# A change to a kernel

A Trainium2 kernel in raw Bass for eight cores. Each change is traced through the code before it is run; then its result is given, and at the end why.

## The inputs

From the reference program:

~~~python
D_MODEL = 1024
BATCH = 1
SEQ = 16384
DEPTH = 1
DEC_BATCH = 8
DEC_SEQ = 32
PAST_LEN = 4096
CHUNK = 64
MIX_WIDTH = D_MODEL
CONV_WIDTH = MIX_WIDTH // 2
CONV_HEADS = 8
CONV_K = 3
CONV_HIST = CONV_K - 1
POOL_WIDTH = MIX_WIDTH - CONV_WIDTH
POOL_WINDOWS = (2, 4, 8, 16)
POOL_GROUPS = len(POOL_WINDOWS)
POOL_GROUP = POOL_WIDTH // POOL_GROUPS
POOL_HIST = max(POOL_WINDOWS) - 1
IN_COLS = 3 * CONV_WIDTH + POOL_WIDTH
D_FF = 4 * D_MODEL
PLE_DIM = 256
EPS = 1e-6
kernel_name = "hybrid_conv_pool_streaming_encoder_step"
def setup_inputs(seed: int = 0) -> dict:
    key = jax.random.key(seed)
    ks = jax.random.split(key, 24)
    f32 = jnp.float32
    nrm = lambda k, s, sc: jax.random.normal(k, s, f32) * sc
    gain = lambda k, s: 1.0 + 0.05 * jax.random.normal(k, s, f32)
    return {
        "x_prompt": nrm(ks[0], (BATCH, SEQ, D_MODEL), 1.0),
        "x_sample": nrm(ks[1], (DEC_BATCH, DEC_SEQ, D_MODEL), 1.0),
        "state_conv": nrm(ks[2], (DEPTH, DEC_BATCH, CONV_HIST, CONV_WIDTH), 1.0),
        "state_pool": nrm(ks[3], (DEPTH, DEC_BATCH, POOL_HIST, POOL_WIDTH), 1.0),
        "p_prompt": nrm(ks[4], (DEPTH, BATCH, SEQ, PLE_DIM), 1.0),
        "p_sample": nrm(ks[5], (DEPTH, DEC_BATCH, DEC_SEQ, PLE_DIM), 1.0),
        "g_mix": gain(ks[6], (DEPTH, D_MODEL)),
        "w_in": nrm(ks[7], (DEPTH, D_MODEL, IN_COLS), D_MODEL ** -0.5),
        "w_conv": nrm(ks[8], (DEPTH, CONV_K, CONV_WIDTH), CONV_K ** -0.5),
        "w_pool": nrm(ks[9], (DEPTH, POOL_GROUPS, POOL_GROUP, POOL_GROUP), POOL_GROUP ** -0.5),
        "pool_scale": gain(ks[10], (DEPTH, POOL_WIDTH)),
        "w_out": nrm(ks[11], (DEPTH, MIX_WIDTH, D_MODEL), MIX_WIDTH ** -0.5),
        "g_mlp": gain(ks[12], (DEPTH, D_MODEL)),
        "w_up": nrm(ks[13], (DEPTH, D_MODEL, D_FF), D_MODEL ** -0.5),
        "w_down": nrm(ks[14], (DEPTH, D_FF, D_MODEL), D_FF ** -0.5),
        "g_ple": gain(ks[15], (DEPTH, D_MODEL)),
        "w_ple": nrm(ks[16], (DEPTH, PLE_DIM, D_MODEL), PLE_DIM ** -0.5),
        "w_ple_gate": nrm(ks[17], (DEPTH, D_MODEL, D_MODEL), D_MODEL ** -0.5),
        "g_final": gain(ks[18], (D_MODEL,)),
    }
~~~

## The kernel

This version passes the check below. Parts that the changes do not touch are left out, as marked.

~~~python
import numpy as np
import concourse.bass as bass
import concourse.mybir as mybir
from concourse.bass_utils import run_bass_kernel_spmd
F32 = mybir.dt.float32
BF16 = mybir.dt.bfloat16
AF = mybir.ActivationFunctionType
ALU = mybir.AluOpType
NCORES = 8
D = 1024
KD = 8
NPT = 2048
NSAMP = 32
NTOK = NPT + NSAMP
NHALO = 16
NT = 5
TN = NTOK // NT
TW0 = TN + NHALO
LASTP = TN - NSAMP
DFF = 4096
NB = 8
FB = DFF // NB
# ... lines 23 to 29 stand in the diff
CHUNK_OF = {zc: (i // 2, i % 2) for i, zc in enumerate(ZORDER)}
NCST = 16 + 64 + 68 + 32
class Node:
    __slots__ = ("i", "engs", "fns", "cost", "preds", "succs", "dma", "flight", "sem", "late", "eng", "val", "table",
                 "store", "left", "ready")
class Prog:
# ... lines 36 to 38 left out
        self.nodes = []
# ... lines 40 to 45 left out
    def _new_sem(self, name):
        cm = self.nc.semaphore(name)
# ... lines 48 to 54 left out
        lo, hi = off, off + nbytes
# ... lines 56 to 60 left out
        assert key not in self.where, key
        self.where[key] = (lo, hi)
        self.near[key] = mine
    def _note(self, engs, fns, cost, reads, writes):
        n = Node()
        n.i, n.engs, n.fns, n.cost = len(self.nodes), engs, fns, cost
        n.preds, n.succs, n.dma, n.flight, n.sem, n.table, n.store = set(), [], False, 0.0, None, None, False
# ... lines 68 to 83 left out
    def op(self, engs, fns, cost, reads=(), writes=(), table=None):
        if not isinstance(engs, tuple):
            engs = (engs,)
        if not isinstance(fns, (list, tuple)):
            fns = [fns]
        n = self._note(engs, list(fns), cost if isinstance(cost, tuple) else (cost,) * len(engs), reads, writes)
        n.table = table
        return n
    def dma(self, queue, fn, kb, reads=(), writes=(), store=False, after=()):
        n = self._note((queue,), [fn], (0.7,), reads, writes)
        n.preds.update(after)
        n.dma, n.flight, n.store = True, kb / 330.0, store
        n.sem = self._new_sem("d%d" % n.i)
        return n
    def schedule(self):
        nodes = self.nodes
        for n in nodes:
# ... lines 101 to 112 stand in the diff
                late = min(late, m.late - (m.cost[0] + m.flight + (2.0 if m.dma else 0.1)))
            n.late = late
        for n in nodes:
# ... lines 116 to 122 left out
        place = {q: 0 for q in fixed}
# ... lines 124 to 130 left out
        wire, table = 0.0, None
        order = {e: [] for e in self.ENGS}
        self.est = {}
# ... lines 134 to 179 left out
    def emit(self, block):
# ... lines 181 to 188 left out
        def run(e):
            def body(h):
                seen = {}
                for n in self.order[e]:
# ... lines 193 to 206 left out
                    last.then_inc(n.sem, 16 if n.dma else 1)
# ... lines 208 to 217 left out
class Bump:
    def __init__(self, base, limit):
        self.p = base
        self.limit = limit
    def take(self, nbytes):
        nbytes = (nbytes + 63) // 64 * 64
        o = self.p
        self.p += nbytes
        assert self.p <= self.limit, ("SBUF arena overflow", self.p, self.limit)
        return o
def c_act(n):
# ... lines 229 to 234 stand in the diff
    return 0.12 + 0.0022 * n
def c_pools(n):
    return 0.10 + 0.00105 * n
def c_pe(n):
    return 0.0025 + n / 2400.0
def build_program(debug=False):
    nc = bass.Bass("TRN2", target_bir_lowering=False)
    def din(name, shape):
        return nc.dram_tensor(name, list(shape), F32, kind="ExternalInput").ap()
# ... lines 244 to 250 stand in the diff
    w_ple = din("w_ple", (128, 2048)); w_gate = din("w_gate", (128, 8192))
    w_pool = din("w_pool", (128, 512))
    yt = dout("yt", (NT, 128, KD * TN))
# ... lines 254 to 256 left out
    ps_cms = [nc.psum_tensor("ps%d" % i, [128, 512], F32) for i in range(8)]
    PS = [cm.__enter__() for cm in ps_cms]
    pg = Prog(nc)
    def vf32(off, n):
        return arena[:, off // 4: off // 4 + n]
    def vbf(off, n):
        return arena[:, off // 4: off // 4 + n // 2].bitcast(BF16)
    bankrot = [0]
    def nextbank():
        b = bankrot[0] % 8
        bankrot[0] += 1
        return b
    per = Bump(0, ARENA_BYTES)
    W = [TW0] + [TN] * (NT - 1)
    X = []
    for t in range(NT):
        o = per.take(KD * W[t] * 4)
# ... lines 274 to 285 stand in the diff
    sthist = cst[:, 80:148].rearrange("p (c n) -> p c n", c=4)
    gcol = cst[:, 148:180].rearrange("p (g k) -> p g k", g=4)
    o = per.take(512); ones = vf32(o, 128); pg.place(("ones",), o, 512)
    o = per.take(64); epsb = vf32(o, 16); pg.place(("epsb",), o, 64)
# ... lines 290 to 298 stand in the diff
        pg.place(("wout", h), wout_o + h * 8192, 8192)
    win_o = per.take(32768)
    win = vbf(win_o, 16384).rearrange("p (h k n) -> p h k n", h=8, k=KD)
# ... lines 302 to 305 left out
    MIX = []
    mix_o = r.p
    for w in range(2):
        o = r.take(KD * TN * 2)
        MIX.append(vbf(o, KD * TN).rearrange("p (k n) -> p k n", k=KD))
# ... lines 311 to 319 stand in the diff
        c = Ctx()
        c.tag = tag
        c.n = n
        c.off = {}
# ... lines 324 to 329 left out
        c.U = piece("U", 4, n + 15)
        c.hcv = piece("hcv", 4, n + 2)
        c.vS = piece("vS", 2, n + 2)
        c.acc = piece("acc", 2, n)
        c.S = piece("S", 2, n + 15)
        c.dT = piece("dT", 4, n, 2)
# ... lines 336 to 338 left out
    CP = make_ctx("p", TN)
    CS = make_ctx("s", NSAMP)
    up_o = [win_o, win_o + 16384]
    UPB = [vbf(q, 4096).rearrange("p (k n) -> p k n", k=KD) for q in up_o]
    DNB = [vbf(q + 8192, 4096).rearrange("p (k n) -> p k n", k=4) for q in up_o]
    for i in range(2):
# ... lines 345 to 390 stand in the diff
                    m //= 2
                    pg.op(adders, lambda e, m=m, base=base: e.tensor_tensor(out=SQA[:, base:base + m], in0=SQA[:, base:base + m],
                                                                            in1=SQA[:, base + m:base + 2 * m], op=ALU.add),
# ... lines 394 to 396 left out
            while parts > 1:
                for i in range(parts // 2):
                    a, b = i * 2 * step, i * 2 * step + step
                    ka, kb = ("sq", 0, a // (2 * TW0)), ("sq", 0, b // (2 * TW0))
                    pg.op(adders, lambda e, a=a, b=b: e.tensor_tensor(out=SQA[:, a:a + n], in0=SQA[:, a:a + n],
                                                                      in1=SQA[:, b:b + n], op=ALU.add),
# ... lines 403 to 519 stand in the diff
        pg.op("pe", [lambda e, C=C, n=n, mo=(0 if C is CP else LASTP): e.matmul(PS[b][:, mo:mo + n], lhsT=wpl[:, c, :], rhs=C.dT[:, c, 0:n],
                                                                               start=True, stop=True) for C, _, n, _ in ss],
              c_pe(TN), reads=[("wpl",)] + [("dT", C.tag, c) for C, _, _, _ in ss], writes=[("ps", b)])
        pg.op("act", lambda e: e.activation(out=MIX[t % 2][:, 4 + c, :], in_=PS[b][:, 0:TN], func=AF.Copy, scale=ccol[:, 12 + c:13 + c]),
              c_act(TN), reads=[("ps", b), ("cst",)], writes=[("mix", t % 2, 4 + c)])
# ... lines 525 to 527 left out
    def ogroup(t, d):
        b = nextbank()
        order = (4, 5, 6, 7, 0, 1, 2, 3)
        pg.op("pe", [lambda e, k=k, ki=ki: e.matmul(PS[b][:, 0:TN], lhsT=wout[:, d // 4, k, (d % 4) * 128:(d % 4) * 128 + 128],
                                                    rhs=MIX[t % 2][:, k, :], start=(ki == 0), stop=(ki == 7))
                     for ki, k in enumerate(order)], KD * c_pe(TN),
              reads=[("mix", t % 2, k) for k in range(KD)] + [("wout", d // 4)], writes=[("ps", b)])
        addback(t, d, b)
    def state_out(C, n, dst):
        T = C.tag
# ... lines 538 to 541 left out
        pg.dma("sp", lambda e: e.dma_start(out=dst.rearrange("p (c n) -> p c n", c=4), in_=C.so), 34, reads=[("so", T)], store=True)
    def load_w2(j):
        pg.dma("pool", lambda e: e.dma_start(out=UPB[j % 2], in_=w_up[j].rearrange("p (k n) -> p k n", k=KD)), 2048, writes=[("up", j % 2)])
# ... lines 545 to 643 stand in the diff
    load_w2(0)
    load_w2(1)
    fw = [0]
    def up(j, t):
# ... lines 648 to 652 left out
    def down(jw, t, mid=()):
        mid = dict(mid)
        for d in range(KD):
# ... lines 656 to 675 stand in the diff
    down([a3], 3)
    for j in range(1, NB - 2):
        for t in range(NT):
            a = up(j, t)
            down([prev[0]], prev[1])
            if t == 0:
# ... lines 682 to 724 stand in the diff
    with nc.Block() as block:
        pg.emit(block)
    pg.close()
# ... lines 728 to 731 left out
def _cst(core, w_conv, pool_scale, sconv, spool, gains):
# ... lines 733 to 738 left out
    hist = np.concatenate([sconv, spool], axis=0).reshape(17, 4, 128)
# ... lines 740 to 742 left out
def _rows(w, k):
    return np.ascontiguousarray(w.reshape(k, 128, -1).transpose(1, 0, 2).reshape(128, -1))
def kernel(x_prompt, x_sample, state_conv, state_pool, p_prompt, p_sample, g_mix, w_in, w_conv,
# ... lines 746 to 751 left out
    shared = {
# ... lines 753 to 760 left out
    for c in range(NCORES):
        m = dict(shared)
        halo = xpr[c * NPT - NHALO:c * NPT] if c > 0 else np.zeros((NHALO, D), np.float32)
# ... lines 764 to 770 stand in the diff
    res = run_bass_kernel_spmd(nc, in_maps, core_ids=list(range(NCORES)))
    rs = res.results
    ys = [np.asarray(rs[c]["yt"]).reshape(NT, 128, KD, TN).transpose(0, 3, 2, 1).reshape(NTOK, D) for c in range(NCORES)]
# ... lines 774 to 777 left out
    last = state(rs[NCORES - 1]["st_p"])
# ... lines 779 to 781 left out
~~~

## The check

Each version is built for the chip and then run in the instruction-level simulator with its race detector on. The run must end, and the outputs must be finite and agree with the reference within bounds. A version can fail by a data race, a semaphore race, a deadlock, NaN or inf, wrong values, a read of memory that it has not written, or a refusal by the build. The simulator fills memory that was never written with NaN and refuses most reads of bytes that still belong to an earlier tile. The race detector takes semaphore waits and drains, with what follows from them, as order. Queue order serves between TensorE's matmuls and transposes, except in the row-tile case below; on another engine it does not order a compute instruction's write after an earlier compute instruction's read, whatever the distance. It also counts as data races, when nothing orders them, two engines on one PSUM bank and 32-partition quadrant, reads included; two matmuls from different row tiles of one tiling mode into one bank and quadrant; and two Pool instructions in which different Q7 cores both read or both write the same 16 partitions, the cores being counted from each operand's start partition. A wait on an engine's compute instruction covers its earlier compute instructions. Most reads of SBUF or PSUM bytes last written under another tensor's name are refused, padding included.

## Change 1, to the kernel above

~~~diff
--- before.py
+++ after.py
@@ -23,7 +23,7 @@
 EPS = 1e-6
 WINDOWS = (2, 4, 8, 16)
 ARENA_BYTES = 212736
-ZORDER = [("v", 0), ("v", 1), ("c", 0), ("c", 1), ("b", 0), ("b", 1), ("u", 0), ("u", 1), ("u", 2), ("u", 3),
+ZORDER = [("u", 0), ("u", 1), ("u", 2), ("u", 3), ("v", 0), ("v", 1), ("c", 0), ("c", 1), ("b", 0), ("b", 1),
           ("v", 2), ("v", 3), ("c", 2), ("c", 3), ("b", 2), ("b", 3)]
 ZBASE = {"b": 0, "c": 512, "v": 1024, "u": 1536}
 CHUNK_COLS = tuple(ZBASE[kind] + 128 * c for kind, c in ZORDER[::2])
@@ -101,12 +101,17 @@
             n.preds = sorted(n.preds, key=lambda m: m.i)
             for m in n.preds:
                 m.succs.append(n)
-        t = 10.0
-        at = {}
+        at, t = {}, 10.0
         for n in nodes:
             if n.engs == ("pe",):
                 t += n.cost[0]
                 at[n.i] = t
+        for _ in range(3):
+            self._pass(at, t)
+            at = {n.i: self.est[n.i][1] for n in nodes if n.engs == ("pe",)}
+            t = max(at.values())
+    def _pass(self, at, t):
+        nodes = self.nodes
         for n in reversed(nodes):
             late = at.get(n.i, t + 20.0)
             for m in n.succs:
@@ -229,6 +234,10 @@
     return 0.12 + 0.00094 * n
 def c_dve(n):
     return 0.15 + 0.00105 * n
+def c_acts(n):
+    return 0.20 + 0.00097 * n
+def c_dves(n):
+    return 0.15 + 0.0013 * n
 def c_dve2(n):
     return 0.10 + 0.00125 * n
 def c_pool(n):
@@ -244,7 +253,7 @@
     def dout(name, shape):
         return nc.dram_tensor(name, list(shape), F32, kind="ExternalOutput").ap()
     xt0 = din("xt0", (128, KD * TW0)); xt = din("xt", (NT - 1, 128, KD * TN))
-    ppt = din("ppt", (128, 2 * NTOK))
+    ppt = din("ppt", (NT, 128, 2 * TN))
     cstd = din("cst", (128, NCST))
     w_in = din("w_in", (8, 128, 2048)); w_out = din("w_out", (2, 128, 4096))
     w_up = din("w_up", (NB, 128, 4096)); w_down = din("w_down", (NB, 128, 4096))
@@ -274,12 +283,9 @@
         X.append(vf32(o, KD * W[t]).rearrange("p (k n) -> p k n", k=KD))
         for k in range(KD):
             pg.place(("x", t, k), o + k * W[t] * 4, W[t] * 4)
-    Hw, H_o = [], []
-    for t in range(NT):
-        o = per.take(KD * W[t] * 2)
-        Hw.append(vbf(o, KD * W[t]).rearrange("p (k n) -> p k n", k=KD))
-        for k in range(KD):
-            pg.place(("H", t, k), o + k * W[t] * 2, W[t] * 2)
+    HBUF, H_o = [], []
+    for i in range(3):
+        H_o.append(per.take(KD * TW0 * 2))
     o = per.take(NCST * 4); cst = vf32(o, NCST); pg.place(("cst",), o, NCST * 4)
     ccol = cst[:, 0:16]
     invc = cst[:, 16:80].rearrange("p (g n) -> p g n", g=4)
@@ -290,9 +296,14 @@
     o = per.take(KD * TW0 * 4); SQA = vf32(o, KD * TW0)
     for q in range(4):
         pg.place(("sq", 0, q), o + q * 2 * TW0 * 4, 2 * TW0 * 4)
+    for k in range(KD):
+        pg.place(("sqk", k), o + k * TW0 * 4, TW0 * 4)
     RT = []
-    for i in range(2):
+    for i in range(4):
         o = per.take(TW0 * 4); RT.append(vf32(o, TW0)); pg.place(("rt", i), o, TW0 * 4)
+    RM = []
+    for t in range(NT):
+        o = per.take(TN * 4); RM.append(vf32(o, TN)); pg.place(("rm", t), o, TN * 4)
     wout_o = per.take(16384)
     wout = vbf(wout_o, 8192).rearrange("p (h k n) -> p h k n", h=2, k=KD)
     for h in range(2):
@@ -311,9 +322,6 @@
         for k in range(KD):
             pg.place(("mix", w, k), o + k * TN * 2, TN * 2)
     o = r.take(1024); wpl = vbf(o, 512).rearrange("p (g n) -> p g n", g=4); pg.place(("wpl",), o, 1024)
-    XG = []
-    for q in range(3):
-        XG.append(vf32(mix_o + q * TW0 * 4, TW0)); pg.place(("xg", q), mix_o + q * TW0 * 4, TW0 * 4)
     class Ctx:
         pass
     def make_ctx(tag, n):
@@ -345,46 +353,63 @@
         pg.place(("up", i), up_o[i], 8192)
         pg.place(("dn", i), up_o[i] + 8192, 8192)
     wgate = vbf(wout_o, 8192).rearrange("p (k n) -> p k n", k=KD); pg.place(("wgate",), wout_o, 16384)
-    FT, RTMP, SG, PTMP = [], [], [], []
-    NF_SLOTS = 4
-    for w in range(NF_SLOTS):
+    FT, TMP = [], []
+    NFT, NTMP = 4, 6
+    for w in range(NFT):
         o = mix_o + ((w + 2) % 4) * 4 * TN * 2
         FT.append(vbf(o, 4 * TN).rearrange("p (k n) -> p k n", k=4))
         for k in range(4):
             pg.place(("fT", w, k), o + k * TN * 2, TN * 2)
-    q = Bump(CP.off["hcv"], CP.off["vS"])
-    for s in range(3):
-        o = q.take(TN * 4); RTMP.append(vf32(o, TN)); pg.place(("rtmp", s), o, TN * 4)
-    q = Bump(mix_o + 2 * KD * TN * 2, CP.off["hcv"])
+    H_o.append(CP.off["U"])
+    H_o.append(CP.off["U"] + KD * TN * 2)
+    for i in range(5):
+        w = TW0 if i < 3 else TN
+        HBUF.append(vbf(H_o[i], KD * w).rearrange("p (k n) -> p k n", k=KD))
+        for k in range(KD):
+            pg.place(("H", i, k), H_o[i] + k * w * 2, w * 2)
+    q = Bump(H_o[4] + KD * TN * 2, ARENA_BYTES)
+    for s in range(NTMP):
+        o = q.take(TN * 4); TMP.append(vf32(o, TN)); pg.place(("tmp", s), o, TN * 4)
     o = q.take(4096); wple = vbf(o, 2048).rearrange("p (k n) -> p k n", k=2); pg.place(("wple",), o, 4096)
+    PT = []
     for s in range(2):
-        o = q.take(TN * 4); SG.append(vf32(o, TN)); pg.place(("sg", s), o, TN * 4)
-    q = Bump(CP.off["vS"], ARENA_BYTES)
-    o = q.take(2 * NTOK * 2); pT = vbf(o, 2 * NTOK).rearrange("p (k n) -> p k n", k=2); pg.place(("pT",), o, 2 * NTOK * 2)
-    for s in range(3):
-        o = q.take(TN * 4); PTMP.append(vf32(o, TN)); pg.place(("ptmp", s), o, TN * 4)
+        o = q.take(2 * TN * 2); PT.append(vbf(o, 2 * TN).rearrange("p (k n) -> p k n", k=2)); pg.place(("pT", s), o, 2 * TN * 2)
+    HA = (0, 1, 0, 1, 0)
+    HB = (2, 1, 0, 3, 4)
     def xs(t, k, full=False):
         return X[t][:, k, :] if full or t else X[0][:, k, NHALO:TW0]
-    def hs(t, k, full=False):
-        return Hw[t][:, k, :] if full or t else Hw[0][:, k, NHALO:TW0]
+    def hs(t, k):
+        return HBUF[HB[t]][:, k, 0:TN]
     rtrot = [0]
     class Norm:
         def __init__(self, t, stage):
             self.t, self.g, self.full = t, stage, stage == 0
             self.n = W[t] if self.full else TN
+        def xg(self):
+            t, g, n = self.t, self.g, self.n
+            i = (HA if self.full else HB)[t]
+            for k in range(KD):
+                pg.op("act", lambda e, k=k: e.activation(out=HBUF[i][:, k, 0:n], in_=xs(t, k, self.full), func=AF.Copy,
+                                                         scale=gcol[:, g, k:k + 1]),
+                      c_acts(n), reads=[("x", t, k), ("cst",)], writes=[("H", i, k)])
         def pre(self, quarters=False, fast=False):
             t, n = self.t, self.n
             per_piece = 2 if quarters else 4
             adders = ("dve",) if fast else ("pool", "dve")
             def cost(m):
-                return c_dve(m) if fast else (c_pool(m), c_dve(m))
+                return c_dves(m) if fast else (c_pool(m), c_dves(m))
             xv = X[t] if self.full or t else X[0][:, :, NHALO:TW0]
             for p in range(KD // per_piece):
                 base = p * per_piece * TW0
                 out = SQA[:, base:base + per_piece * n].rearrange("p (k n) -> p k n", k=per_piece)
                 keys = [("sq", 0, (p * per_piece) // 2 + i) for i in range(per_piece // 2)]
-                pg.op("act", lambda e, out=out, p=p: e.activation(out=out, in_=xv[:, p * per_piece:(p + 1) * per_piece, :],
-                                                                 func=AF.Square), c_act(per_piece * n),
+                src = xv[:, p * per_piece:(p + 1) * per_piece, :]
+                def square(e, out=out, src=src):
+                    if e is nc.vector:
+                        return e.tensor_tensor(out=out, in0=src, in1=src, op=ALU.mult)
+                    return e.activation(out=out, in_=src, func=AF.Square)
+                pg.op(("act", "dve") if quarters else "act", square,
+                      (c_act(per_piece * n), c_dves(per_piece * n)) if quarters else c_act(per_piece * n),
                       reads=[("x", t, p * per_piece + i) for i in range(per_piece)], writes=keys)
                 m = per_piece * n
                 while m > n:
@@ -403,117 +428,147 @@
                           cost(n), reads=[ka, kb], writes=[ka])
                 parts //= 2
                 step *= 2
+        def tail(self):
+            t, n, b = self.t, self.n, nextbank()
+            i = rtrot[0] % 4
+            rtrot[0] += 1
+            rt, rk = self.rt, self.rk = RT[i][:, 0:n], ("rt", i)
+            at = lambda k: SQA[:, k * TW0:k * TW0 + n]
+            key = lambda k: ("sq", 0, k // 2)
+            for k in range(KD):
+                def square(e, k=k):
+                    if e is nc.vector:
+                        return e.tensor_tensor(out=at(k), in0=xs(t, k), in1=xs(t, k), op=ALU.mult)
+                    return e.activation(out=at(k), in_=xs(t, k), func=AF.Square)
+                pg.op(("act", "dve"), square, (c_act(n), c_dves(n)), reads=[("x", t, k)], writes=[("sqk", k)])
+                if 1 <= k <= 5:
+                    pg.op("dve", lambda e, k=k: e.tensor_tensor(out=at(0), in0=at(0), in1=at(k), op=ALU.add), c_dves(n),
+                          reads=[("sqk", 0), ("sqk", k)], writes=[("sqk", 0)])
+            for i, k in enumerate((0, 6, 7)):
+                pg.op("pe", lambda e, i=i, k=k: e.matmul(PS[b][:, 0:n], lhsT=ones, rhs=at(k), start=(i == 0), stop=(i == 2)), 4 * c_pe(n),
+                      reads=[("ones",), ("sqk", k)], writes=[("ps", b)])
+            pg.op("act", lambda e: e.activation(out=rt[:, 0:1], in_=epsb[:, 0:1], func=AF.Sqrt), 0.2,
+                  reads=[("tmp", i) for i in range(NTMP)], writes=[rk], table="sqrt")
+            pg.op("act", lambda e: e.activation(out=rt, in_=PS[b][:, 0:n], func=AF.Sqrt, bias=epsb[:, 0:1], scale=1.0 / D),
+                  c_acts(n), reads=[("ps", b), ("epsb",)], writes=[rk], table="sqrt")
+            pg.op("dve", lambda e: e.reciprocal(out=rt, in_=rt), 0.05 + 0.0065 * n, reads=[rk], writes=[rk])
         def S(self):
-            n, b, i = self.n, nextbank(), rtrot[0] % 2
-            rtrot[0] += 1
-            self.i = i
-            rt = RT[i][:, 0:n]
+            n, b = self.n, nextbank()
+            if self.g == 1:
+                self.rt, self.rk = RM[self.t], ("rm", self.t)
+            else:
+                i = rtrot[0] % 4
+                rtrot[0] += 1
+                self.rt, self.rk = RT[i][:, 0:n], ("rt", i)
+            rt, rk = self.rt, self.rk
             pg.op("pe", lambda e: e.matmul(PS[b][:, 0:n], lhsT=ones, rhs=SQA[:, 0:n], start=True, stop=True), 4 * c_pe(n),
                   reads=[("ones",), ("sq", 0, 0)], writes=[("ps", b)])
             pg.op("act", lambda e: e.activation(out=rt, in_=PS[b][:, 0:n], func=AF.Sqrt, bias=epsb[:, 0:1], scale=1.0 / D),
-                  c_act(n), reads=[("ps", b), ("epsb",)], writes=[("rt", i)], table="sqrt")
-            pg.op("dve", lambda e: e.reciprocal(out=rt, in_=rt), 0.1 + 0.006 * n, reads=[("rt", i)], writes=[("rt", i)])
-        def h(self, fast=False):
+                  c_acts(n), reads=[("ps", b), ("epsb",)], writes=[rk], table="sqrt")
+            pg.op("dve", lambda e: e.reciprocal(out=rt, in_=rt), 0.05 + 0.0065 * n, reads=[rk], writes=[rk])
+            if self.full:
+                i = rtrot[0] % 4
+                rtrot[0] += 1
+                r2, r2k = RT[i][:, 0:n], ("rt", i)
+                self.r2, self.r2k = r2, r2k
+                pg.op("act", lambda e: e.activation(out=r2, in_=rt, func=AF.Square), c_act(n), reads=[rk], writes=[r2k])
+        def y(self, shared=()):
             t, g, n = self.t, self.g, self.n
             for k in range(KD):
-                if fast and k in (3, 5, 7):
-                    q = k // 2 - 1
-                    pg.op("act", lambda e, k=k, q=q: e.activation(out=XG[q], in_=xs(t, k, self.full), func=AF.Copy, scale=gcol[:, g, k:k + 1]),
-                          c_act(n), reads=[("x", t, k), ("cst",)], writes=[("xg", q)])
-                    pg.op("pool", lambda e, k=k, q=q: e.tensor_tensor(out=hs(t, k, self.full), in0=XG[q], in1=RT[self.i][:, 0:n], op=ALU.mult),
-                          c_pool(n), reads=[("xg", q), ("rt", self.i)], writes=[("H", t, k)])
-                    continue
-                pg.op("dve", lambda e, k=k: e.scalar_tensor_tensor(out=hs(t, k, self.full), in0=xs(t, k, self.full),
-                                                                   scalar=gcol[:, g, k:k + 1], in1=RT[self.i][:, 0:n],
-                                                                   op0=ALU.mult, op1=ALU.mult),
-                      c_dve2(n), reads=[("x", t, k), ("rt", self.i), ("cst",)], writes=[("H", t, k)])
-        def y(self):
-            t, g, n = self.t, self.g, self.n
-            for k in range(KD):
-                pg.op("dve", lambda e, k=k: e.scalar_tensor_tensor(out=xs(t, k), in0=xs(t, k), scalar=gcol[:, g, k:k + 1],
-                                                                   in1=RT[self.i][:, 0:n], op0=ALU.mult, op1=ALU.mult),
-                      c_dve2(n), reads=[("x", t, k), ("rt", self.i), ("cst",)], writes=[("x", t, k)])
+                if k in shared:
+                    pg.op("act", lambda e, k=k: e.activation(out=xs(t, k), in_=xs(t, k), func=AF.Copy, scale=gcol[:, g, k:k + 1]),
+                          c_acts(n), reads=[("x", t, k), ("cst",)], writes=[("x", t, k)])
+                    pg.op("pool", lambda e, k=k: e.tensor_tensor(out=xs(t, k), in0=xs(t, k), in1=self.rt, op=ALU.mult),
+                          c_pool(n), reads=[("x", t, k), self.rk], writes=[("x", t, k)])
+                else:
+                    pg.op("dve", lambda e, k=k: e.scalar_tensor_tensor(out=xs(t, k), in0=xs(t, k), scalar=gcol[:, g, k:k + 1],
+                                                                       in1=self.rt, op0=ALU.mult, op1=ALU.mult),
+                          c_dve2(n), reads=[("x", t, k), self.rk, ("cst",)], writes=[("x", t, k)])
                 if k % 2 == 1:
                     src = X[t][:, k - 1:k + 1, NHALO:TW0] if t == 0 else X[t][:, k - 1:k + 1, :]
                     pg.dma("sp", lambda e, k=k, src=src: e.dma_start(
                         out=yt[t][:, (k - 1) * TN:(k + 1) * TN].rearrange("p (k n) -> p k n", k=2), in_=src), 2 * TN / 2.0,
                         reads=[("x", t, k - 1), ("x", t, k)], store=True)
-        def all(self, **kw):
+        def sums(self, **kw):
             self.pre(**kw)
             self.S()
-            self.h(**{a: kw[a] for a in kw if a == "fast"})
     def segs(t):
         if t == 0:
             return [(CP, 0, TN, NHALO)]
         if t < NT - 1:
             return [(CP, 0, TN, 0)]
         return [(CP, 0, LASTP, 0), (CS, LASTP, NSAMP, 0)]
-    def zgroup(t, kind, c, split=False):
-        b, (ch, half), zn = nextbank(), CHUNK_OF[(kind, c)], W[t]
-        fns = [lambda e, k=k: e.matmul(PS[b][:, 0:zn], lhsT=win[:, ch, k, half * 128:half * 128 + 128], rhs=Hw[t][:, k, :],
+    def zmm(t, kind, c, split=False):
+        b, (ch, half), zn, hi = nextbank(), CHUNK_OF[(kind, c)], W[t], HA[t]
+        fns = [lambda e, k=k: e.matmul(PS[b][:, 0:zn], lhsT=win[:, ch, k, half * 128:half * 128 + 128], rhs=HBUF[hi][:, k, 0:zn],
                                        start=(k == 0), stop=(k == 7)) for k in range(KD)]
         if split:
             for k in range(KD):
-                pg.op("pe", fns[k], c_pe(zn), reads=[("win", ch), ("H", t, k)], writes=[("ps", b)])
+                pg.op("pe", fns[k], c_pe(zn), reads=[("win", ch), ("H", hi, k)], writes=[("ps", b)])
         else:
-            pg.op("pe", fns, KD * c_pe(zn), reads=[("win", ch)] + [("H", t, k) for k in range(KD)], writes=[("ps", b)])
-        slot = c % 2
-        for C, p0, n, hist in segs(t):
-            T = C.tag
-            mo = 0 if C is CP else LASTP
-            z0 = p0 + hist
-            if kind == "u":
-                lead = 15 if hist else 0
-                pg.op("act", lambda e, C=C, n=n, z0=z0, lead=lead: e.activation(out=C.U[:, c, 15 - lead:15 + n], in_=PS[b][:, z0 - lead:z0 + n], func=AF.Copy),
-                      c_act(n), reads=[("ps", b)], writes=[("U", T, c)])
-                src, skey, L = C.U[:, c, :], ("U", T, c), n + 15
-                for lev in range(c + 1):
-                    sh = 1 << lev
-                    lo = 15 if lev == c else (1 << (lev + 1)) - 1
-                    dst = C.S[:, lev % 2, :]
-                    pg.op("pool", lambda e, dst=dst, src=src, lo=lo, sh=sh, L=L: e.tensor_tensor(
-                        out=dst[:, lo:L], in0=src[:, lo:L], in1=src[:, lo - sh:L - sh], op=ALU.add), c_pool(n),
-                        reads=[skey], writes=[("S", T, lev % 2)])
-                    src, skey = dst, ("S", T, lev % 2)
-                sums, oth = src[:, 15:15 + n], 1 - (c % 2)
-                tmpd = C.S[:, oth, 15:15 + n]
-                pg.op("pool", lambda e, tmpd=tmpd, sums=sums: e.tensor_scalar(out=tmpd, in0=sums, scalar1=1.0 / WINDOWS[c], scalar2=0.0,
-                                                                              op0=ALU.mult, op1=ALU.add), c_pools(n),
-                      reads=[skey], writes=[("S", T, oth)])
-                if hist:
-                    pg.op("pool", lambda e, tmpd=tmpd, sums=sums: e.tensor_tensor(out=tmpd[:, 0:16], in0=sums[:, 0:16], in1=invc[:, c, :],
-                                                                                  op=ALU.mult), 0.2,
-                          reads=[skey, ("cst",), ("S", T, oth)], writes=[("S", T, oth)])
-                pg.op("pool", lambda e, tmpd=tmpd, C=C, n=n: e.tensor_tensor(out=C.dT[:, c, 0:n], in0=tmpd, in1=C.U[:, c, 15:15 + n],
-                                                                             op=ALU.subtract), c_pool(n),
-                      reads=[("S", T, oth), ("U", T, c)], writes=[("dT", T, c)])
-            elif kind == "v":
-                lead = 2 if hist else 0
-                pg.op("act", lambda e, C=C, n=n, z0=z0, lead=lead: e.activation(out=C.vS[:, slot, 2 - lead:2 + n], in_=PS[b][:, z0 - lead:z0 + n], func=AF.Copy),
-                      c_act(n), reads=[("ps", b)], writes=[("vS", T, slot)])
-            elif kind == "c":
-                lead = 2 if hist else 0
-                pg.op("dve", lambda e, C=C, n=n, z0=z0, lead=lead: e.tensor_tensor(
-                    out=C.hcv[:, c, 2 - lead:2 + n], in0=PS[b][:, z0 - lead:z0 + n], in1=C.vS[:, slot, 2 - lead:2 + n], op=ALU.mult),
-                    c_dve(n), reads=[("ps", b), ("vS", T, slot)], writes=[("hcv", T, c)])
-                pg.op("dve", lambda e, C=C, n=n: e.tensor_scalar(out=C.acc[:, slot, 0:n], in0=C.hcv[:, c, 0:n], scalar1=ccol[:, c:c + 1],
-                                                                 scalar2=None, op0=ALU.mult), 0.1 + 0.0008 * n,
-                      reads=[("hcv", T, c), ("cst",)], writes=[("acc", T, slot)])
-                for tap in (1, 2):
-                    pg.op("dve", lambda e, tap=tap, C=C, n=n: e.scalar_tensor_tensor(
-                        out=C.acc[:, slot, 0:n], in0=C.hcv[:, c, tap:tap + n], scalar=ccol[:, 4 * tap + c:4 * tap + c + 1],
-                        in1=C.acc[:, slot, 0:n], op0=ALU.mult, op1=ALU.add), c_dve2(n),
-                        reads=[("hcv", T, c), ("cst",), ("acc", T, slot)], writes=[("acc", T, slot)])
-            else:
-                pg.op("dve", lambda e, C=C, n=n, z0=z0, mo=mo: e.tensor_tensor(
-                    out=MIX[t % 2][:, c, mo:mo + n], in0=PS[b][:, z0:z0 + n], in1=C.acc[:, slot, 0:n], op=ALU.mult), c_dve(n),
-                    reads=[("ps", b), ("acc", T, slot)], writes=[("mix", t % 2, c)])
+            pg.op("pe", fns, KD * c_pe(zn), reads=[("win", ch)] + [("H", hi, k) for k in range(KD)], writes=[("ps", b)])
+        return b
+    def zev(t, kind, c, b):
+        for seg in segs(t):
+            zevac(t, kind, c, b, c % 2, N1[t], *seg)
         if kind == "u" and t < NT - 1:
-            pg.op("pool", lambda e: e.tensor_copy(out=CP.U[:, c, 0:15], in_=CP.U[:, c, TN:TN + 15]), 0.2,
+            pg.op("pool", lambda e: e.tensor_copy(out=CP.U[:, c, 0:15], in_=CP.U[:, c, TN:TN + 15]), 0.3,
                   reads=[("U", "p", c)], writes=[("U", "p", c)])
         if kind == "c" and t < NT - 1:
             pg.op("dve", lambda e: e.tensor_copy(out=CP.hcv[:, c, 0:2], in_=CP.hcv[:, c, TN:TN + 2]), 0.1,
                   reads=[("hcv", "p", c)], writes=[("hcv", "p", c)])
+    def zevac(t, kind, c, b, slot, N, C, p0, n, hist):
+        T = C.tag
+        mo = 0 if C is CP else LASTP
+        z0 = p0 + hist
+        if kind == "u":
+            lead = 15 if hist else 0
+            pg.op("dve", lambda e: e.tensor_tensor(out=C.U[:, c, 15 - lead:15 + n], in0=PS[b][:, z0 - lead:z0 + n],
+                                                   in1=N.rt[:, z0 - lead:z0 + n], op=ALU.mult),
+                  c_dve(n), reads=[("ps", b), N.rk], writes=[("U", T, c)])
+            src, skey, L = C.U[:, c, :], ("U", T, c), n + 15
+            for lev in range(c + 1):
+                sh = 1 << lev
+                lo = 15 if lev == c else (1 << (lev + 1)) - 1
+                dst = C.S[:, lev % 2, :]
+                pg.op("pool", lambda e, dst=dst, src=src, lo=lo, sh=sh: e.tensor_tensor(
+                    out=dst[:, lo:L], in0=src[:, lo:L], in1=src[:, lo - sh:L - sh], op=ALU.add), c_pool(n),
+                    reads=[skey], writes=[("S", T, lev % 2)])
+                src, skey = dst, ("S", T, lev % 2)
+            sums, oth = src[:, 15:15 + n], 1 - (c % 2)
+            pg.op("dve", lambda e: e.scalar_tensor_tensor(out=C.dT[:, c, 0:n], in0=sums, scalar=1.0 / WINDOWS[c],
+                                                          in1=C.U[:, c, 15:15 + n], op0=ALU.mult, op1=ALU.subtract),
+                  c_dve2(n), reads=[skey, ("U", T, c)], writes=[("dT", T, c)])
+            if hist:
+                tmp = C.S[:, oth, 15:31]
+                pg.op("pool", lambda e: e.tensor_tensor(out=tmp, in0=sums[:, 0:16], in1=invc[:, c, :], op=ALU.mult), 0.25,
+                      reads=[skey, ("cst",)], writes=[("S", T, oth)])
+                pg.op("pool", lambda e: e.tensor_tensor(out=C.dT[:, c, 0:16], in0=tmp, in1=C.U[:, c, 15:31], op=ALU.subtract), 0.25,
+                      reads=[("S", T, oth), ("U", T, c)], writes=[("dT", T, c)])
+        elif kind == "v":
+            lead = 2 if hist else 0
+            pg.op("dve", lambda e: e.tensor_tensor(out=C.vS[:, slot, 2 - lead:2 + n], in0=PS[b][:, z0 - lead:z0 + n],
+                                                   in1=N.r2[:, z0 - lead:z0 + n], op=ALU.mult),
+                  c_dve(n), reads=[("ps", b), N.r2k], writes=[("vS", T, slot)])
+        elif kind == "c":
+            lead = 2 if hist else 0
+            pg.op("dve", lambda e: e.tensor_tensor(
+                out=C.hcv[:, c, 2 - lead:2 + n], in0=PS[b][:, z0 - lead:z0 + n], in1=C.vS[:, slot, 2 - lead:2 + n], op=ALU.mult),
+                c_dve(n), reads=[("ps", b), ("vS", T, slot)], writes=[("hcv", T, c)])
+            pg.op("act", lambda e: e.activation(out=C.acc[:, slot, 0:n], in_=C.hcv[:, c, 0:n], func=AF.Copy, scale=ccol[:, c:c + 1]),
+                  c_acts(n), reads=[("hcv", T, c), ("cst",)], writes=[("acc", T, slot)])
+            for tap in (1, 2):
+                pg.op("dve", lambda e, tap=tap: e.scalar_tensor_tensor(
+                    out=C.acc[:, slot, 0:n], in0=C.hcv[:, c, tap:tap + n], scalar=ccol[:, 4 * tap + c:4 * tap + c + 1],
+                    in1=C.acc[:, slot, 0:n], op0=ALU.mult, op1=ALU.add), c_dve2(n),
+                    reads=[("hcv", T, c), ("cst",), ("acc", T, slot)], writes=[("acc", T, slot)])
+            pg.op(("dve", "pool"), lambda e: e.tensor_tensor(out=C.acc[:, slot, 0:n], in0=C.acc[:, slot, 0:n], in1=N.rt[:, z0:z0 + n],
+                                                             op=ALU.mult), (c_dves(n), c_pool(n)),
+                  reads=[("acc", T, slot), N.rk], writes=[("acc", T, slot)])
+        else:
+            pg.op("dve", lambda e: e.tensor_tensor(
+                out=MIX[t % 2][:, c, mo:mo + n], in0=PS[b][:, z0:z0 + n], in1=C.acc[:, slot, 0:n], op=ALU.mult), c_dve(n),
+                reads=[("ps", b), ("acc", T, slot)], writes=[("mix", t % 2, c)])
     def pmgroup(t, c):
         b = nextbank()
         ss = segs(t)
@@ -545,99 +600,119 @@
         pg.dma("pool", lambda e: e.dma_start(out=DNB[j % 2], in_=w_down[j].rearrange("p (k n) -> p k n", k=4)), 2048, writes=[("dn", j % 2)])
     rrot = [0]
     def ugroup(j, t, w, c):
-        b, rs = nextbank(), rrot[0] % 3
+        b, rs, hi = nextbank(), rrot[0] % NTMP, HB[t]
         rrot[0] += 1
         pg.op("pe", [lambda e, k=k: e.matmul(PS[b][:, 0:TN], lhsT=UPB[j % 2][:, k, c * 128:(c + 1) * 128], rhs=hs(t, k),
                                              start=(k == 0), stop=(k == 7)) for k in range(KD)], KD * c_pe(TN),
-              reads=[("up", j % 2)] + [("H", t, k) for k in range(KD)], writes=[("ps", b)])
-        pg.op("act", lambda e: e.activation(out=RTMP[rs], in_=PS[b][:, 0:TN], func=AF.Relu), c_act(TN),
-              reads=[("ps", b)], writes=[("rtmp", rs)])
-        pg.op(("dve", "pool"), lambda e: e.tensor_tensor(out=FT[w % NF_SLOTS][:, c, :], in0=RTMP[rs], in1=RTMP[rs], op=ALU.mult),
-              (c_dve(TN), c_pool(TN)), reads=[("rtmp", rs)], writes=[("fT", w % NF_SLOTS, c)])
+              reads=[("up", j % 2)] + [("H", hi, k) for k in range(KD)], writes=[("ps", b)])
+        pg.op("dve", lambda e: e.scalar_tensor_tensor(out=TMP[rs], in0=PS[b][:, 0:TN], scalar=0.0, in1=RM[t], op0=ALU.max, op1=ALU.mult),
+              c_dve(TN), reads=[("ps", b), ("rm", t)], writes=[("tmp", rs)])
+        pg.op("act", lambda e: e.activation(out=FT[w % NFT][:, c, :], in_=TMP[rs], func=AF.Square), c_act(TN),
+              reads=[("tmp", rs)], writes=[("fT", w % NFT, c)])
     def dgroup(jw, t, d):
         b = nextbank()
         prs = [(j, w, k) for j, w in jw for k in range(4)]
         pg.op("pe", [lambda e, i=i, j=j, w=w, k=k: e.matmul(PS[b][:, 0:TN], lhsT=DNB[j % 2][:, k, d * 128:(d + 1) * 128],
-                                                            rhs=FT[w % NF_SLOTS][:, k, :], start=(i == 0), stop=(i == len(prs) - 1))
+                                                            rhs=FT[w % NFT][:, k, :], start=(i == 0), stop=(i == len(prs) - 1))
                      for i, (j, w, k) in enumerate(prs)], len(prs) * c_pe(TN),
-              reads=[("fT", w % NF_SLOTS, k) for _, w, k in prs] + [("dn", j % 2) for j, _ in jw], writes=[("ps", b)])
+              reads=[("fT", w % NFT, k) for _, w, k in prs] + [("dn", j % 2) for j, _ in jw], writes=[("ps", b)])
         addback(t, d, b)
-    grot = [0]
-    def cgroup(t, d):
-        q, qs = grot[0] % 3, grot[0] % 2
-        grot[0] += 1
-        bp, bg = nextbank(), nextbank()
-        pg.op("pe", [lambda e, k=k: e.matmul(PS[bp][:, 0:TN], lhsT=wple[:, k, d * 128:(d + 1) * 128], rhs=pT[:, k, t * TN:(t + 1) * TN],
+    def cmm(t, d):
+        hi, bp, bg = HB[t], nextbank(), nextbank()
+        pg.op("pe", [lambda e, k=k: e.matmul(PS[bp][:, 0:TN], lhsT=wple[:, k, d * 128:(d + 1) * 128], rhs=PT[t % 2][:, k, :],
                                              start=(k == 0), stop=(k == 1)) for k in range(2)], 2 * c_pe(TN),
-              reads=[("pT",), ("wple",)], writes=[("ps", bp)])
+              reads=[("pT", t % 2), ("wple",)], writes=[("ps", bp)])
         pg.op("pe", [lambda e, k=k: e.matmul(PS[bg][:, 0:TN], lhsT=wgate[:, k, d * 128:(d + 1) * 128], rhs=hs(t, k),
                                              start=(k == 0), stop=(k == 7)) for k in range(KD)], KD * c_pe(TN),
-              reads=[("H", t, k) for k in range(KD)] + [("wgate",)], writes=[("ps", bg)])
-        pg.op("act", lambda e: e.activation(out=SG[qs], in_=PS[bg][:, 0:TN], func=AF.Sigmoid), c_act(TN),
-              reads=[("ps", bg)], writes=[("sg", qs)], table="sigmoid")
-        pg.op("dve", lambda e: e.tensor_tensor(out=PTMP[q], in0=PS[bp][:, 0:TN], in1=SG[qs], op=ALU.mult), c_dve(TN),
-              reads=[("ps", bp), ("sg", qs)], writes=[("ptmp", q)])
-        pg.op(("pool", "dve"), lambda e: e.tensor_tensor(out=xs(t, d), in0=xs(t, d), in1=PTMP[q], op=ALU.add), (c_pool(TN), c_dve(TN)),
-              reads=[("ptmp", q), ("x", t, d)], writes=[("x", t, d)])
-    xq = []
-    for q4, eng in ((0, "sp"), (1, "act"), (2, "sp"), (3, "act")):
-        xq.append(pg.dma(eng, lambda e, q4=q4: e.dma_start(out=X[0][:, 2 * q4:2 * q4 + 2, :],
-                                                 in_=xt0[:, 2 * q4 * TW0:(2 * q4 + 2) * TW0].rearrange("p (k n) -> p k n", k=2)),
-               TW0, writes=[("x", 0, 2 * q4), ("x", 0, 2 * q4 + 1)]))
-    pg.dma("sp", lambda e: e.dma_start(out=cst, in_=cstd), 90, writes=[("cst",)])
-    pg.op("dve", lambda e: e.memset(epsb, EPS), 0.1, writes=[("epsb",)])
-    pg.op("dve", lambda e: e.memset(ones, 1.0), 0.1, writes=[("ones",)])
-    pg.op("act", lambda e: e.activation(out=RT[0][:, 0:1], in_=epsb[:, 0:1], func=AF.Sqrt), 0.2, reads=[("epsb",)],
-          writes=[("rt", 0)], table="sqrt")
+              reads=[("H", hi, k) for k in range(KD)] + [("wgate",)], writes=[("ps", bg)])
+        return bp, bg
+    def cev(t, d, banks):
+        (bp, bg), qs, N = banks, rrot[0] % NTMP, N3[t]
+        rrot[0] += 1
+        pg.op("dve", lambda e: e.tensor_tensor(out=TMP[qs], in0=PS[bg][:, 0:TN], in1=N.rt, op=ALU.mult), c_dve(TN),
+              reads=[("ps", bg), N.rk], writes=[("tmp", qs)])
+        pg.op("act", lambda e: e.activation(out=TMP[qs], in_=TMP[qs], func=AF.Sigmoid), c_act(TN),
+              reads=[("tmp", qs)], writes=[("tmp", qs)], table="sigmoid")
+        pg.op("dve", lambda e: e.tensor_tensor(out=TMP[qs], in0=PS[bp][:, 0:TN], in1=TMP[qs], op=ALU.mult), c_dve(TN),
+              reads=[("ps", bp), ("tmp", qs)], writes=[("tmp", qs)])
+        pg.op(("pool", "dve"), lambda e: e.tensor_tensor(out=xs(t, d), in0=xs(t, d), in1=TMP[qs], op=ALU.add), (c_pool(TN), c_dves(TN)),
+              reads=[("tmp", qs), ("x", t, d)], writes=[("x", t, d)])
+    def loadp(t):
+        pg.dma("pool", lambda e: e.dma_start(out=PT[t % 2], in_=ppt[t].rearrange("p (k n) -> p k n", k=2)), 416,
+               writes=[("pT", t % 2)])
+    N1 = [Norm(t, 0) for t in range(NT)]
+    N2 = [Norm(t, 1) for t in range(NT)]
+    N3 = [Norm(t, 2) for t in range(NT)]
+    NL = [Norm(t, 3) for t in range(NT)]
     def loadwin(h, after=()):
         return pg.dma("pool", lambda e: e.dma_start(out=win[:, h, :, :], in_=w_in[h].rearrange("p (k n) -> p k n", k=KD)), 1024,
                       writes=[("win", h)], after=after)
     def loadx(t, after):
-        for hf in range(2):
-            pg.dma("sp", lambda e, hf=hf: e.dma_start(out=X[t][:, 4 * hf:4 * hf + 4, :],
-                                                      in_=xt[t - 1][:, 4 * hf * TN:(4 * hf + 4) * TN].rearrange("p (k n) -> p k n", k=4)),
-                   4 * TN / 2.0, writes=[("x", t, 4 * hf + i) for i in range(4)], after=after)
-    wq = [loadwin(0, [xq[1]])]
-    for h in range(1, 8):
-        wq.append(loadwin(h, [wq[h - 3]] if h > 2 else ()))
-    loadx(1, [wq[0]])
-    for h in range(2):
-        pg.dma("pool", lambda e, h=h: e.dma_start(out=wout[:, h, :, :], in_=w_out[h].rearrange("p (k n) -> p k n", k=KD)), 2048,
-               writes=[("wout", h)])
+        return [pg.dma("sp", lambda e, hf=hf: e.dma_start(out=X[t][:, 4 * hf:4 * hf + 4, :],
+                                                          in_=xt[t - 1][:, 4 * hf * TN:(4 * hf + 4) * TN].rearrange("p (k n) -> p k n", k=4)),
+                       4 * TN / 2.0, writes=[("x", t, 4 * hf + i) for i in range(4)], after=after) for hf in range(2)]
+    pg.dma("act", lambda e: e.dma_start(out=cst, in_=cstd), 90, writes=[("cst",)])
+    wq = [loadwin(0)]
+    xq = []
+    for q4, eng in ((0, "sp"), (1, "act"), (2, "sp"), (3, "act")):
+        xq.append(pg.dma(eng, lambda e, q4=q4: e.dma_start(out=X[0][:, 2 * q4:2 * q4 + 2, :],
+                                                           in_=xt0[:, 2 * q4 * TW0:(2 * q4 + 2) * TW0].rearrange("p (k n) -> p k n", k=2)),
+                         TW0, writes=[("x", 0, 2 * q4), ("x", 0, 2 * q4 + 1)]))
+    pg.op("dve", lambda e: e.memset(epsb, EPS), 0.1, writes=[("epsb",)])
+    pg.op("dve", lambda e: e.memset(ones, 1.0), 0.1, writes=[("ones",)])
+    pg.op("act", lambda e: e.activation(out=RT[3][:, 0:1], in_=epsb[:, 0:1], func=AF.Sqrt), 0.2, reads=[("epsb",)],
+          writes=[("rt", 3)], table="sqrt")
+    wq.append(loadwin(1, [xq[0]]))
+    wq.append(loadwin(2, [xq[2]]))
     pg.dma("pool", lambda e: e.dma_start(out=wpl, in_=w_pool.rearrange("p (g n) -> p g n", g=4)), 128, writes=[("wpl",)])
-    loadx(2, [wq[7]])
-    loadx(3, [wq[7]])
-    loadx(4, [wq[7]])
-    N1 = [Norm(t, 0) for t in range(NT)]
-    N2 = [Norm(t, 1) for t in range(NT)]
-    N3 = [Norm(t, 2) for t in range(NT)]
-    NL = [Norm(t, 3) for t in range(NT)]
+    x1 = loadx(1, [wq[0]])
+    wq.append(loadwin(3, [wq[1]]))
+    wq.append(loadwin(4, [wq[2]]))
+    wq.append(loadwin(5, [x1[1]]))
+    wq.append(loadwin(6, [wq[4]]))
+    wq.append(loadwin(7, [wq[5]]))
+    wo = [pg.dma("pool", lambda e, h=h: e.dma_start(out=wout[:, h, :, :], in_=w_out[h].rearrange("p (k n) -> p k n", k=KD)), 2048,
+                 writes=[("wout", h)], after=[wq[6 + h]]) for h in range(2)]
+    loadx(4, loadx(3, loadx(2, [wo[0]])))
     pg.op("dve", lambda e: e.tensor_copy(out=CS.hcv[:, :, 0:2], in_=sthist[:, :, 0:2]), 0.1, reads=[("cst",)],
           writes=[("hcv", "s", c) for c in range(4)])
     pg.op("dve", lambda e: e.tensor_copy(out=CS.U[:, :, 0:15], in_=sthist[:, :, 2:17]), 0.1, reads=[("cst",)],
           writes=[("U", "s", c) for c in range(4)])
-    N1[0].all(quarters=True, fast=True)
-    def zrun(t, lo, hi):
+    def zrun(t, lo, hi, early=0):
+        held = []
         for i in range(lo, hi):
             kind, c = ZORDER[i]
-            if t > 0 and i == 6:
-                for c2 in range(4):
-                    pmgroup(t - 1, c2)
-            zgroup(t, kind, c, split=(t == 0 and i == 0))
-            if t > 0 and 7 <= i < 15:
-                ogroup(t - 1, i - 7)
+            held.append((kind, c, zmm(t, kind, c, split=(t == 0 and i == 0))))
+            if len(held) == early:
+                N1[t].S()
+                early = 0
+            if not early:
+                for kind, c, b in held:
+                    if t > 0 and kind == "u":
+                        pmgroup(t - 1, c)
+                    zev(t, kind, c, b)
+                held = []
+            if t > 0 and 5 <= i < 13:
+                ogroup(t - 1, i - 5)
             if t > 0 and i == 8 and t + 1 < NT:
-                N1[t + 1].all()
-            if i == 5 and t >= 2:
-                N2[t - 2].all()
-    zrun(0, 0, 8)
-    N1[1].all()
-    zrun(0, 8, 10)
-    zrun(1, 0, 6)
-    zrun(0, 10, 16)
-    zrun(1, 6, 16)
-    for t in range(2, NT):
-        zrun(t, 0, 16)
+                N1[t + 1].xg()
+                N1[t + 1].sums()
+            if i == 6 and t >= 2:
+                if t == 2:
+                    N2[0].xg()
+                N2[t - 2].sums()
+    N1[0].xg()
+    N1[0].pre(quarters=True, fast=True)
+    zrun(0, 0, 6, early=2)
+    N1[1].xg()
+    N1[1].pre(fast=True)
+    zrun(1, 0, 4, early=4)
+    zrun(0, 6, 16)
+    zrun(1, 4, 16)
+    zrun(2, 0, 16)
+    zrun(3, 0, 16)
+    N2[1].xg()
+    zrun(4, 0, 16)
     L = NT - 1
     state_out(CP, LASTP, st_p)
     state_out(CS, NSAMP, st_s)
@@ -656,20 +731,24 @@
             dgroup(jw, t, d)
             for st in mid.get(d, ()):
                 st()
+    N2[2].xg()
     a0 = up(0, 0)
     for c in range(4):
         pmgroup(L, c)
     a1 = up(0, 1)
     for d in range(KD):
         ogroup(L, d)
-    N2[L - 1].all()
+    N2[L - 1].xg()
+    N2[L - 1].sums()
     down([a0], 0)
     pg.dma("pool", lambda e: e.dma_start(out=wgate, in_=w_gate.rearrange("p (k n) -> p k n", k=KD)), 4096, writes=[("wgate",)])
     pg.dma("pool", lambda e: e.dma_start(out=wple, in_=w_ple.rearrange("p (k n) -> p k n", k=2)), 1024, writes=[("wple",)])
-    pg.dma("pool", lambda e: e.dma_start(out=pT, in_=ppt.rearrange("p (k n) -> p k n", k=2)), 2080, writes=[("pT",)])
+    loadp(0)
+    loadp(1)
     a2 = up(0, 2)
+    N2[L].xg()
     down([a1], 1)
-    N2[L].all()
+    N2[L].sums()
     a3 = up(0, 3)
     down([a2], 2)
     prev = (up(0, 4), 4)
@@ -682,43 +761,62 @@
                 load_w2(j + 1)
             prev = (a, t)
     j = NB - 2
-    def cstage(t, mid=()):
+    def cstage(t, mid=(), early=0):
         mid = dict(mid)
+        held = []
         for d in range(KD):
-            cgroup(t, d)
+            held.append((d, cmm(t, d)))
+            if len(held) == early:
+                N3[t].S()
+                early = 0
+            if not early:
+                for d2, banks in held:
+                    cev(t, d2, banks)
+                held = []
             for st in mid.get(d, ()):
                 st()
+        if t + 2 < NT:
+            loadp(t + 2)
     def last(t):
         NL[t].S()
-        NL[t].y()
+        NL[t].y((1, 4, 7) if t >= 3 else ())
     pair = {0: [up(j, 0)]}
     down([prev[0]], prev[1])
     load_w2(j + 1)
     pair[1] = [up(j, 1)]
     pair[0].append(up(j + 1, 0))
     down(pair[0], 0)
+    N3[0].xg()
+    N3[0].pre()
     pair[1].append(up(j + 1, 1))
     pair[2] = [up(j, 2)]
-    down(pair[1], 1, {4: [N3[0].all]})
+    N3[0].S()
+    down(pair[1], 1)
+    N3[1].xg()
+    N3[1].pre()
     pair[2].append(up(j + 1, 2))
-    cstage(0, {5: [N3[1].all]})
+    cstage(0, {4: [N3[1].S]})
     NL[0].pre()
     pair[3] = [up(j, 3)]
     down(pair[2], 2)
     last(0)
+    N3[2].xg()
+    N3[2].pre()
     pair[3].append(up(j + 1, 3))
-    cstage(1, {5: [N3[2].all]})
+    cstage(1, {4: [N3[2].S]})
     NL[1].pre()
     pair[4] = [up(j, 4)]
     down(pair[3], 3)
     last(1)
+    N3[3].xg()
+    N3[3].pre()
     pair[4].append(up(j + 1, 4))
-    cstage(2, {1: [lambda: down(pair[4], 4), N3[3].all]})
-    cstage(3, {1: [N3[4].all, NL[2].pre], 7: [lambda: last(2)]})
+    cstage(2, {1: [lambda: down(pair[4], 4), N3[3].S, N3[4].xg, N3[4].pre]})
+    cstage(3, {1: [N3[4].S, NL[2].pre], 7: [lambda: last(2)]})
     NL[3].pre()
     cstage(4, {6: [lambda: last(3)]})
-    NL[4].pre(quarters=True, fast=True)
-    last(4)
+    NL[4].tail()
+    NL[4].y((1, 4, 7))
     pg.schedule()
     if debug:
         return pg
@@ -764,7 +862,8 @@
         tok = np.concatenate([xpr[c * NPT:(c + 1) * NPT], xsm[c]], axis=0)
         m["xt0"] = _rows(np.concatenate([halo, tok[:TN]], axis=0).T, KD)
         m["xt"] = np.stack([_rows(tok[t * TN:(t + 1) * TN].T, KD) for t in range(1, NT)])
-        m["ppt"] = _rows(np.concatenate([ppr[c * NPT:(c + 1) * NPT], psmp[c]], axis=0).T, 2)
+        pt = np.concatenate([ppr[c * NPT:(c + 1) * NPT], psmp[c]], axis=0)
+        m["ppt"] = np.stack([_rows(pt[t * TN:(t + 1) * TN].T, 2) for t in range(NT)])
         m["cst"] = _cst(c, f(w_conv)[0], f(pool_scale)[0], sc[c], spl[c], gains)
         in_maps.append(m)
     nc = build_program()
~~~

### Trace

1. Hunks in order.
   - `ZORDER` puts u0..u3 first.
   - `schedule` runs a new `_pass` three times.
   - New cost functions are added, and `ppt` is split per tile.
   - Five H tensors become `HBUF`: three in `per`, two over `CP.off["U"]`.
   - Keys `sqk`, four `RT` and five `RM` are added; `XG` goes. `TMP`, `wple` and `PT` are re-placed.
   - `Norm` is split into `xg`, `pre`, `tail`, `S`, `y`. The root factor moves from H into the evacuations.
   - `zgroup` becomes `zmm`/`zev`/`zevac`, and `cgroup` becomes `cmm`/`cev`.
   - Load order, the main sequence and host packing of `ppt` change.

2. Space, in bytes (TN=416, TW0=432). X takes 13824+4*13312=67072, HBUF 3*6912=20736, cst 768, ones 512, epsb 64, SQA 13824, RT 6912, RM 8320, wout 16384 and win 32768, which sums to 167360. The old total was 168384. If `r` begins there (its line is left out), mix ends at 180672, wpl at 181696 and `so` (68 * 4, rounded up) at 182016, where U begins. H3 and H4 take 13312, TMP 9984, wple 4096 and PT 3328, ending at 212736 against 212736. The context pieces start 1024 bytes lower than in the passing version. It fits, with 0 bytes spare.

3. Does the new order keep column chunks whole? Pairs are u0u1, u2u3, v0v1, c0c1, b0b1, v2v3, c2c3, b2b3. Each is 256 adjacent columns, and `CHUNK_COLS` takes every even entry, so `CHUNK_OF` agrees.

4. Arithmetic of the deferred factor. H now holds g*x.
   - u: `U = ps*rt`, correct.
   - v: `vS = ps*r2`, with r2 the square of rt. c: `hcv = ps*vS` then carries both factors, so the stored history and `sthist` have one scale.
   - The filtered `acc` is multiplied by `N.rt[:, z0:z0+n]` for b's factor. At t=0 that is 16:432 in a width of 432; at t=4 the sample part is 384:416. Both are in range.
   - MLP: max(ps,0)*rm squared equals relu(h)^2, since rm is positive.
   - Gate: sigmoid(ps*rt). Core 0's zero halo gives 1e6*0=0, finite.

5. RT slots in program order. N1[0] takes 0,1 and N1[1] takes 2,3. N1[2] takes 0,1 inside `zrun(1,4,16)`, after `zrun(0,6,16)` has ended. N1[3] takes 2,3 and N1[4] takes 0,1. Then N3[0]=2, N3[1]=3, NL[0]=0, N3[2]=1, NL[1]=2, N3[3]=3, N3[4]=0, NL[2]=1, NL[3]=2, tail=3. `cstage(2)` reads slot 1 while slot 3 is written; `cstage(4)` reads slot 0 while slot 2 is written. No live slot is overwritten. N2 uses its own `RM[t]`, which persists.

6. Is SQA overwritten between a `pre` and its `S`? N1[0].pre is followed by S after two zmm, then N1[1].pre, then S after four zmm. Late part: N3[1].pre then S at d=4 of `cstage(0)`, and only then NL[0].pre. N3[4].pre comes in `cstage(2)`, S at d=1 of `cstage(3)`, then NL[2].pre; `last(2)` at d=7 consumes it before NL[3].pre. Each pair is closed.

7. HBUF lifetimes: HA=(0,1,0,1,0), HB=(2,1,0,3,4). N1[2] overwrites buffer 0 in `zrun(1)` at i=8, when all of tile 0's matmuls are issued. N2[1].xg goes to buffer 1 only after `zrun(3)`, and N2[2].xg to buffer 0 only after `zrun(4)`. N2[3].xg lands on U after `state_out` and `ogroup(L)`. N3[t].xg always follows `up(j+1,t)`. The `H` keys are placed at matching bytes, as overlap tracking needs.

8. `up(0,0)` comes before `pmgroup(L)`. Can TMP destroy dT? TMP covers U+13312 to U+23296, and CP's dT begins at 6912+6720+3392+3328+3456=23808. It is untouched. FT slots 0 and 1 lie in MIX[1], while tile 4 uses MIX[0]. wple and PT are loaded after these readers, with keys over those bytes.

9. The interleave of tiles 0 and 1: `zrun(1,0,4,early=4)` holds banks b..b+3, S takes b+4, and pmgroups take b+5, b+6, b+7, b. The last reuses u0's bank, already evacuated by `zev` for c=0. `pmgroup(0,c)` precedes the write of dT c, and tile 0's U tail was copied at its own u. `ogroup(0)` starts at i=5 of `zrun(1,4,16)`, after every b of tile 0. For later tiles pmgroups finish at i=3, before i=5.

10. Engine rules. Each new DVE op has at most one PSUM input, and no Pool op touches PSUM. As the Trainium skill's PSUM page says, two engines on one bank and quadrant collide. Each evacuated bank is read by one engine: u, v, c, b, `bg` and `bp` by DVE. Keys `ps` order the rest.

11. The window fix-up: for c=0 sums are in S0 and oth=1; for c=3 sums are in S1 and oth=0. DVE writes dT in full, then Pool rewrites 0:16. Both declare `("dT", T, c)`, so the second waits. Reads of U and S are declared.

12. `tail`: at(0) collects k=1..5, then three matmuls read 0, 6, 7 with start only on the first and stop on the last. All eight squares are summed once. `epsb` is undeclared in the warm-up Sqrt. It is written only at the start, and ACT's first Sqrt declared that read, so the order already holds. The local `i` is rebound only after `rt` and `rk` are fixed.

13. Does `e is nc.vector` pick the right branch? It needs the handle given by `emit` to be the same object. Those lines are left out, so this remains a risk: on a mismatch, `activation` would be called on DVE and the build would stop.

14. Three `_pass` runs: sorting of preds and appending of succs stay in `schedule`, so they happen once. `order`, `est`, `wire` and `table` are reset inside. The reset of `left` and `ready` is in lines left out, right under `for n in nodes:` and inside `_pass`. All preds are earlier nodes, so no cycle forms.

15. PT: loadp(0) and (1), then loadp(t+2) after `cstage(t)` into the same parity; host packing (NT,128,832) matches 2*TN. DMAs number about 70, each with its own semaphore, below the 256 on the core, of which some are reserved.

16. Weighing: slots, banks, buffers and scaling all close. The riskiest new access is H buffers 3 and 4 with TMP over the mixer scratch, closed by `N2[L - 1].xg()` standing after `ogroup(L, d)` and by dT starting above TMP. The engine identity test and the unseen scheduler lines are what remains. The forecast is a pass.

Verdict before the run: it passes the check (chance of passing: 84 in 100).

### Result

The version passed the check.

## Why change 1 passed

A near version failed with a data race:

~~~text
PsumBankConflict: PSUM bank conflict (core 0): DVE READ(ps7) and the earlier Activation READ(ps7) both use PSUM bank 7, partitions 0-31, and nothing orders them: the earlier instruction is Activation instruction #31 and engine DVE is only synchronized with Activation instructions through #26.
Prior Instruction I-664 : ACT Activation out=[dt.bfloat16@arena_set+86592:[[106368, 128], [1, 416]]] in=[dt.float32@ps7_set:[[512, 128], [1, 416]], 0, dt.float32@arena_set+21967:[[53184, 128], [1, 1]], 0] func=ActivationFunctionType.Copy  update:S[s_act]++1
[cut]
~~~

From that version to this one (the hunks that bear on the fault; 13 others are left out):

~~~diff
--- before.py
+++ after.py
@@ -661,8 +688,7 @@
                 early = 0
             if not early:
-                if t > 0 and i - len(held) < 0:
-                    for c2 in range(4):
-                        pmgroup(t - 1, c2)
                 for kind, c, b in held:
+                    if t > 0 and kind == "u":
+                        pmgroup(t - 1, c)
                     zev(t, kind, c, b)
                 held = []
~~~

The tightest place is the bank rotation in `zrun(1, 0, 4, early=4)`. `zrun(0, 0, 6, early=2)` uses seven banks (six `zmm`, one `S`), 0 to 6. Tile 1's u0 to u3 then get banks 7, 0, 1, 2, `S` gets 3, and the four pmgroups get 4, 5, 6, 7. That is nine takes from eight banks.

The near version ran all four, `for c2 in range(4): pmgroup(t - 1, c2)`, before any `zev`. `pmgroup(0, 3)` thus took bank 7 while u0 was unevacuated. Its matmul overwrote u0, its ACT copy read the bank, and then u0's DVE multiply read it. No write stands between the two reads, so the keys order nothing.

The message fits. Its ACT output, bf16 element 86592, is byte 173184, which is 167360 + 7*832 or `MIX[0][:, 7, :]`. Its scale, fp32 element 21967, is cst column 15. Both mean c=3. That its DVE read is u0's is likely, since the DVE instruction is not printed; wrong u0 values are also likely (not run).

Now `if t > 0 and kind == "u": pmgroup(t - 1, c)` stands before each `zev`, so u0 leaves bank 7 before `pmgroup(0, 3)` rewrites it. The deciding bank rule comes from the message and the PSUM skill page; the missing order comes from the code.

On a chip. No chip run of this version is shown, and a pass in the simulator leaves that open.

The trace in hindsight. Step 9 decided it: it counted the pmgroups as "b+5, b+6, b+7, b" and closed the reuse with u0's earlier `zev`, the exact point where the near version fails. Step 10's "Keys `ps` order the rest" is thin, because keys order no pair of reads when no write stands between them; the near message shows such a pair.

Recounted and right: 167360 and 168384, dT at 23808, the RT slots, and about 70 DMAs (69). Steps 2 and 8 rest partly on left-out placement lines; the near message supports mix at 167360. Steps 13 and 14 left doubts about unseen `emit` and scheduler lines. The pass settles that the build accepts both and that the outputs agree.

To carry over. When evacuations are held back behind several matmul groups, count every `nextbank()` taken between a bank's write and its read, the norm's and the pool groups' included. The ninth take from eight banks must come after the first bank's evacuation in program order.
